# A change to a kernel

A Trainium2 kernel in Tile for eight cores. Each change is traced through the code before it is run; then its result is given, and at the end why.

## The inputs

From the reference program:

~~~python
D_MODEL = 1024
BATCH = 1
SEQ = 1024
DEPTH = 2
GRID_W = 64
CTX_LEN = 256
N_MIXERS = 4
MIX_CONV = 0
MIX_POOL = 1
MIX_MLA = 2
MIX_CHUNK = 3
BRANCH = D_MODEL
EPS = 1e-6
CONV_WIDTH = 31
POOL_WINDOWS = (2, 4, 8, 16)
POOL_GROUP = BRANCH // len(POOL_WINDOWS)
MLA_HEADS = D_MODEL // 128
MLA_NOPE = 128
MLA_ROPE = 64
MLA_V = 128
MLA_Q_RANK = 3 * D_MODEL // 8
MLA_KV_RANK = D_MODEL // 4
MLA_KVC = MLA_KV_RANK + MLA_ROPE
MLA_SCALE = (MLA_NOPE + MLA_ROPE) ** -0.5
ROPE_THETA = 10000.0
Q_BLOCK = 128
CHUNK = 128
CHUNK_GROUPS = 8
CHUNK_GC = BRANCH // CHUNK_GROUPS
kernel_name = 'hybrid_interleaved_diffusion_block'
_drawn_inputs = setup_float32
def setup_float32(seed: int = 0) -> dict:
    key = jax.random.key(0)
    ks = iter(jax.random.split(key, 40))
    def nrm(shape, s):
        return jax.random.normal(next(ks), shape, jnp.float32) * s
    nA, nB, nC, nD = (_n_layers_of(k) for k in range(N_MIXERS))
    D, E = D_MODEL, BRANCH
    HQK = MLA_HEADS * (MLA_NOPE + MLA_ROPE)
    HKV = MLA_HEADS * (MLA_NOPE + MLA_V)
    HV = MLA_HEADS * MLA_V
    return {
        'x': nrm((BATCH, SEQ, D), 1.0),
        'c': nrm((BATCH, D), 1.0),
        'ctx': nrm((BATCH, CTX_LEN, D), 1.0),
        'c_ctx': nrm((D,), 1.0),
        'norm_g': 1.0 + nrm((DEPTH, D), 0.05),
        'w_mod': nrm((DEPTH, D, 3 * D), 0.5 * D ** -0.5),
        'b_mod': nrm((DEPTH, 3 * D), 0.01),
        'cv_w_in': nrm((nA, D, 3 * E), D ** -0.5),
        'cv_dw': nrm((nA, CONV_WIDTH, E), CONV_WIDTH ** -0.5),
        'cv_db': nrm((nA, E), 0.01),
        'cv_ln_g': 1.0 + nrm((nA, E), 0.05),
        'cv_ln_b': nrm((nA, E), 0.01),
        'cv_w_out': nrm((nA, E, D), E ** -0.5),
        'pl_w_in': nrm((nB, D, 2 * E), D ** -0.5),
        'pl_w_grp': nrm((nB, len(POOL_WINDOWS), POOL_GROUP, POOL_GROUP), POOL_GROUP ** -0.5),
        'pl_scale': 1.0 + nrm((nB, E), 0.05),
        'pl_w_out': nrm((nB, E, D), E ** -0.5),
        'ml_w_in': nrm((nC, D, MLA_KVC + MLA_Q_RANK + HV), D ** -0.5),
        'ml_q_norm': 1.0 + nrm((nC, MLA_Q_RANK), 0.05),
        'ml_kv_norm': 1.0 + nrm((nC, MLA_KV_RANK), 0.05),
        'ml_w_uq': nrm((nC, MLA_Q_RANK, HQK), MLA_Q_RANK ** -0.5),
        'ml_w_ukv': nrm((nC, MLA_KV_RANK, HKV), MLA_KV_RANK ** -0.5),
        'ml_nope_norm': 1.0 + nrm((nC, 2, MLA_NOPE), 0.05),
        'ml_rope_norm': 1.0 + nrm((nC, 2, MLA_ROPE), 0.05),
        'ml_w_out': nrm((nC, HV, D), HV ** -0.5),
        'ch_w_in': nrm((nD, D, 3 * E), D ** -0.5),
        'ch_ln_g': 1.0 + nrm((nD, E), 0.05),
        'ch_ln_b': nrm((nD, E), 0.01),
        'ch_w_s': nrm((nD, CHUNK_GROUPS, CHUNK, CHUNK), CHUNK ** -0.5),
        'ch_b_s': 1.0 + nrm((nD, CHUNK, CHUNK_GROUPS), 0.05),
        'ch_w_out': nrm((nD, E, D), E ** -0.5),
    }
def setup_float32(seed=0):
    import zlib
    import numpy as np
    out = dict(_drawn_inputs(seed))
    spreads = {}
    factors = {'norm_g': 3.738,
     'b_mod': 6.801,
     'cv_db': 8.0,
     'cv_ln_g': 8.0,
     'cv_ln_b': 33.185,
     'pl_scale': 6.262}
    for name, (base, spread) in spreads.items():
        noise = np.random.default_rng([zlib.crc32(name.encode()), seed]).standard_normal(out[name].shape)
        drawn = base * np.exp(spread * noise) if base else spread * noise
        out[name] = jnp.asarray(drawn.astype(out[name].dtype))
    for name, factor in factors.items():
        out[name] = (out[name] * factor).astype(out[name].dtype)
    return out
def setup_inputs():
    return {k: jnp.asarray(v).astype(jnp.bfloat16) for k, v in setup_float32(0).items()}
~~~

## The kernel

This version passes the check below.

~~~python
import numpy as np
import ml_dtypes
import concourse.bass as bass
from concourse import mybir
from concourse.libnrt import PhysicalAddress, get_dma_mask_from_physical, logical_to_physical_core_id
BF = mybir.dt.bfloat16
F32 = mybir.dt.float32
ACT = mybir.ActivationFunctionType
ALU = mybir.AluOpType
AX = ("core_a", "core_b", "hbm")
EPS = 1e-6
P = 128
H = 144
def input_shard_spec():
    return {
        "x": (None, AX, None),
        "w_mod": (None, None, AX),
        "b_mod": (None, AX),
        "cv_dw": (None, None, AX),
        "cv_db": (None, AX),
    }
def _consts():
    bf = ml_dtypes.bfloat16
    cm = np.zeros((P, 256), np.float32)
    cm[:, :P] = np.eye(P)
    cm[np.arange(P), P + np.arange(P) % 32] = 1
    L = 1024
    tab = np.zeros((8, P, 544), np.float32)
    for core in range(8):
        t = core * P + np.arange(P)
        for g in range(4):
            h = 1 << g
            tab[core, :, g * P:(g + 1) * P] = 1.0 / (np.minimum(t + h, L) - np.maximum(t - h, 0))
        for w in range(2):
            i = core * P - 8 + 16 * w + np.arange(P)
            tab[core, :, 512 + w] = (i >= 0) & (i < L)
        for i in range(8):
            if core > 0:
                tab[core, (core - 1) * 16 + 8 + i, 514 + i] = 1
            if core < 7:
                tab[core, (core + 1) * 16 + i, 522 + i] = 1
    return cm.astype(bf), tab.reshape(8 * P, 544).astype(bf)
def kernel(tc, ins, outs):
    nc = tc.nc
    out = outs[0]
    cm_np, tab_np = _consts()
    cm_d = nc.inline_tensor(cm_np, name="cmask")
    tab_d = nc.inline_tensor(tab_np, name="ctab")
    G8 = [list(range(8))]
    V, S, T, PL = nc.vector, nc.scalar, nc.tensor, nc.gpsimd
    dma = nc.sync.dma_start
    dma2 = nc.scalar.dma_start
    pools = [tc.tile_pool(name="sb", bufs=1), tc.tile_pool(name="ps", bufs=8, space=bass.MemoryType.PSUM)]
    sb, pp = [p.__enter__() for p in pools]
    def st(shape, dt=BF, name=None, tag=None):
        return sb.tile(shape, dt, name=name, tag=tag or name)
    def ps(dt=F32, name="psb"):
        return pp.tile([P, 512 if dt == F32 else 1024], dt, name=name, tag="ps")
    def after(a, b, sync=False):
        cls = mybir.DependencyClass.Sync if sync else mybir.DependencyClass.NoSync
        tc.add_manual_dep(a.ins, b.ins.name, mybir.DependencyInfo(cls, mybir.DependencyReason.DATA), reason="order")
        return a
    vra = st([30, P], BF, "vra")
    cm = st([P, 256], BF, "cm")
    xo = st([P, 1024], BF, "xo")
    wm = [st([P, 8, 384], BF, f"wm{i}") for i in range(2)]
    wmr = [ins["w_mod"][i].rearrange("(k p) n -> p k n", p=P) for i in range(2)]
    dma(out=xo[:], in_=ins["x"][0])
    dma2(out=cm[:], in_=cm_d[:, :])
    dma2(out=vra[0:8, :], in_=ins["c"][0].rearrange("(k p) -> k p", p=P))
    dma(out=wm[0][:], in_=wmr[0])
    ident = cm[:, 0:P]
    mask = cm[:, P:P + 32]
    ones = st([P, P], BF, "ones")
    V.memset(ones[:], 1.0)
    onesf = st([P, P], F32, "onesf")
    PL.memset(onesf[:], 1.0)
    nhalf = st([P, 2], F32, "nhalf")
    V.memset(nhalf[:], -0.5)
    warm = st([P, 1], BF, "warm")
    S.activation(warm[:], ones[:, 0:1], ACT.Silu)
    dma2(out=vra[8:24, :], in_=ins["norm_g"][:, :].rearrange("a (k p) -> (a k) p", p=P))
    dma2(out=vra[24:30, :], in_=ins["b_mod"][:, :].rearrange("a (m p) -> (a m) p", p=P))
    xe = st([16, 1024], BF, "xe")
    pid = nc.sync.partition_id()
    w0 = st([P, 8, 3, P], BF, "w0")
    wi = ins["cv_w_in"][0].rearrange("(k p) n -> p k n", p=P)
    def load_w0(j):
        return dma(out=w0[:, :, j, :], in_=wi[:, :, bass.ds(pid * P + j * 1024, P)])
    load_w0(1)
    dma(out=xe[0:8, :], in_=ins["x"][0, 0:8, :])
    dma(out=xe[8:16, :], in_=ins["x"][0, 120:128, :])
    vrb = st([32, P], BF, "vrb")
    PL.memset(vrb[:], 0.0)
    dwr = st([31, P], BF, "dwr")
    dma(out=dwr[:], in_=ins["cv_dw"][0])
    dma(out=vrb[0:8, :], in_=ins["cv_ln_g"][0].rearrange("(k p) -> k p", p=P))
    dma(out=vrb[8:16, :], in_=ins["cv_ln_b"][0].rearrange("(k p) -> k p", p=P))
    dma(out=vrb[24:25, :], in_=ins["cv_db"][:, :])
    marks = st([P, 16], BF, "marks")
    nmark = [0]
    def mark():
        n = nmark[0]
        nmark[0] += 1
        return after(PL.memset(marks[0:1, n:n + 1], 0.0), cc.last_trigger)
    xg = [st([P, 8, 2, P], BF, f"xg{i}") for i in range(4)]
    modg = [st([P, 8, 3], F32, f"modg{i}") for i in range(2)]
    edg = st([P, 1024], BF, "edg")
    sgr = st([P, 8, H], BF, "sgr")
    yrx = st([P, 8, H + 4], BF, "yrx")
    V.memset(yrx[:], 1.0)
    yr = yrx[:, :, 2:H + 2]
    shared = xg + modg + [edg, sgr, yrx]
    ctx = tc.collective(replica_groups=G8, shared_outs=[t[:] for t in shared], sems=len(shared) + 4)
    cc = ctx.__enter__()
    sem = {id(t): s for t, s in zip(shared, cc.sems)}
    fsem = cc.sems[len(shared):]
    def gather(dst, src, pat):
        inc = cc.remote_dma_broadcast_einops(dst[:], src, remote_sem=sem[id(dst)], repeat=pat)
        cc.wait_inc(sem[id(dst)], inc, acquire=[dst[:]])
        return mark()
    def a2a(dst, src_tile):
        src = src_tile[:]
        src = bass.AP(src.tensor, src.offset, [list(src.ap[0]), [P, 8], [1, H]])
        view = dst[:, :, 2:H + 2] if dst is yrx else dst[:]
        inc = cc.remote_dma_broadcast_einops(view, src, remote_sem=sem[id(dst)],
                                             rearrange="R p S f -> S p R f")
        cc.wait_inc(sem[id(dst)], inc, acquire=[dst[:]])
        return mark()
    def spin(n, src, dep=None, w=512):
        pj = ps(F32, "pj")
        for _ in range(n):
            r = T.matmul(pj[:, 0:w], ident, src, start=True, stop=True)
            if dep is not None:
                after(r, dep)
        return r
    ss2 = st([P, 2], F32, "ss2")
    ssx = st([P, 1], F32, "ssx")
    junk = st([P, 512], BF, "junk")
    junk2 = st([P, 512], BF, "junk2")
    S.activation(junk[:], xo[:, 0:512], ACT.Square, accum_out=ss2[:, 0:1])
    V.scalar_tensor_tensor(junk2[:], xo[:, 512:1024], 1.0, xo[:, 512:1024], ALU.mult, ALU.mult, accum_out=ss2[:, 1:2])
    V.tensor_tensor(ssx[:], ss2[:, 0:1], ss2[:, 1:2], ALU.add)
    rx = st([P, 1], F32, "rx")
    V.tensor_scalar(rx[:], ssx[:], 1.0 / 1024, EPS, ALU.mult, ALU.add)
    PL.tensor_tensor(rx[:], rx[:], nhalf[:, 0:1], ALU.pow)
    xh = st([P, 1024], BF, "xh")
    xs = st([P, 8, P], BF, "xs")
    def send_x(i):
        c = slice(256 * i, 256 * i + 256)
        V.tensor_scalar(xh[:, c], xo[:, c], rx[:], None, ALU.mult)
        tp = ps(BF, "tp")
        for j in range(2):
            T.transpose(tp[:, j * P:(j + 1) * P], xh[:, (2 * i + j) * P:(2 * i + j + 1) * P], ident)
        (S.copy if i == 1 else V.tensor_copy)(xs[:, 2 * i:2 * i + 2, :].rearrange("p k f -> p (k f)"), tp[:, 0:256])
        return gather(xg[i], xs[:, 2 * i:2 * i + 2, :], "R p k f -> S p R k f")
    cp0 = send_x(0)
    tv = ps(BF, "tv")
    T.transpose(tv[:, 0:30], vra[:, :], ident[0:30, 0:30])
    vec = st([P, 30], F32, "vec")
    V.tensor_copy(vec[:], tv[:, 0:30])
    sc_ = st([P, 8], BF, "silc")
    S.activation(sc_[:], vec[:, 0:8], ACT.Silu)
    mods = [st([P, 3], F32, f"mods{i}") for i in range(2)]
    def mod(i, dep=None):
        pm = ps(F32, "pm")
        for m in range(3):
            for k in range(8):
                r = T.matmul(pm[:, m:m + 1], wm[i][:, k, m * P:(m + 1) * P], sc_[:, k:k + 1], start=k == 0, stop=k == 7)
                if dep is not None:
                    after(r, dep)
        V.tensor_tensor(mods[i][:], pm[:, 0:3], vec[:, 24 + 3 * i:27 + 3 * i], ALU.add)
        gather(modg[i], mods[i][:], "R p m -> S p R m")
    def mod_vec(i, dep=None):
        A = st([P, 8], F32, f"A{i}")
        mg = modg[i][:].rearrange("p r m -> p (r m)")
        a = V.scalar_tensor_tensor(A[:], mg[:, 8:16], 1.0, vec[:, 8 + 8 * i:16 + 8 * i], ALU.add, ALU.mult)
        if dep is not None:
            after(a, dep)
        return A, mg[:, 0:8], mg[:, 16:24]
    mod(0)
    A0, sh0, gt0 = mod_vec(0)
    after(load_w0(0), cp0, True)
    send_x(1)
    send_x(2)
    cp3 = send_x(3)
    after(load_w0(2), cp3, True)
    xT = st([P, 8, H], BF, "xT")
    tp = ps(BF, "tp")
    for k in range(8):
        T.transpose(tp[:, k * P:(k + 1) * P], xo[:, k * P:(k + 1) * P], ident)
    S.copy(xT[:, :, 8:136], tp[:, :].rearrange("p (k f) -> p k f", k=8))
    after(dma(out=wm[1][:], in_=wmr[1]), cp3, True)
    tab = st([P, 544], BF, "tab")
    after(dma(out=tab[:], in_=tab_d[bass.ds(pid * P, P), :]), cp3, True)
    sel = tab[:, 514:530]
    wo0 = st([P, 8, 1024], BF, "wo0")
    wo1 = st([P, 8, 1024], BF, "wo1")
    wpl = st([P, 8, 2048], BF, "wpl")
    wgrp = st([P, 4, 2, 256], BF, "wgrp")
    plsb = st([P, 1024], BF, "plsb")
    wo0r = ins["cv_w_out"][0].rearrange("(k p) n -> p k n", p=P)
    wo1r = ins["pl_w_out"][0].rearrange("(k p) n -> p k n", p=P)
    wplr = ins["pl_w_in"][0].rearrange("(k p) n -> p k n", p=P)
    for hh in range(2):
        s4 = slice(4 * hh, 4 * hh + 4)
        after(dma(out=wo0[:, s4, :], in_=wo0r[:, s4, :]), cp3, True)
    after(dma(out=wgrp[:], in_=ins["pl_w_grp"][0].rearrange("g (c p) n -> p g c n", p=P)), cp3, True)
    after(dma(out=plsb[:], in_=ins["pl_scale"][:, :].broadcast_to([P, 1024])), cp3, True)
    sh0b = st([P, 8], BF, "sh0b")
    V.tensor_copy(sh0b[:], sh0)
    w0s = st([P, 3, 8, P], BF, "w0s")
    def scale_w0(j):
        for k in range(8):
            w = V.tensor_scalar(w0s[:, j, k, :], w0[:, k, j, :], A0[:, k:k + 1], None, ALU.mult)
            if j == 2:
                after(w, bacp)
    bias0 = st([P, 3], F32, "bias0")
    scale_w0(1)
    scale_w0(0)
    onw = st([P, 512], BF, "onw")
    PL.memset(onw[:], 1.0)
    pin = [[ps(F32, "pin") for _ in range(2)] for _ in range(2)]
    def inproj(acc, j, h, i, last=True):
        r = None
        for kk in range(2):
            k = 2 * i + kk
            r = T.matmul(acc[:, :], w0s[:, j, k, :], xg[i][:, 4 * h:4 * h + 4, kk, :], start=k == 0, stop=last and k == 7)
        return r
    def inproj_h(h, i):
        inproj(pin[h][1], 1, h, i)
        r = inproj(pin[h][0], 0, h, i, False)
        if i == 3:
            r = T.matmul(pin[h][0][:, :], dba[:], onw[:], start=False, stop=True)
        return r
    pb0 = ps(F32, "pb0")
    def bias_mm(n, j, dep):
        for k in range(8):
            m = T.matmul(pb0[:, n:n + 1], w0[:, k, j, :], sh0b[:, k:k + 1], start=k == 0, stop=k == 7, skip_group_check=True)
            after(m, dep)
        return m
    for h in range(2):
        r = inproj(pin[h][1], 1, h, 0)
    r = spin(2, xo[:, 0:512], r)
    for h in range(2):
        pin0 = inproj(pin[h][0], 0, h, 0, False)
    pinb = pin0
    for h in range(2):
        inproj_h(h, 1)
    tvb = ps(BF, "tvb")
    after(T.transpose(tvb[:, 0:32], vrb[:, :], ident[0:32, 0:32]), pinb)
    pdw = ps(F32, "pdw")
    for p in range(4):
        for j in range(4):
            m = T.matmul(pdw[32 * p:32 * p + 32, 8 * j:8 * j + 8], dwr[:, 32 * j:32 * j + 32], ident[0:31, p:32:4],
                     start=True, stop=True, tile_position=(0, 32 * p), skip_group_check=True)
            after(m, pinb)
    bias_mm(0, 1, pinb)
    bias_mm(2, 0, pin0)
    for h in range(2):
        inproj_h(h, 2)
    V.tensor_scalar(bias0[:, 0:1], pb0[:, 0:1], 0.5, None, ALU.mult)
    V.tensor_copy(bias0[:, 2:3], pb0[:, 2:3])
    dba = st([P, P], BF, "dba")
    bacp = V.tensor_scalar(dba[:], ident, bias0[:, 2:3], None, ALU.mult)
    vecb = st([P, 32], F32, "vecb")
    V.tensor_copy(vecb[:], tvb[:, 0:32])
    lng, lnb, db = vecb[:, 0:8], vecb[:, 8:16], vecb[:, 24:25]
    dwt = st([P, 4, 8], BF, "dwt")
    S.copy(dwt[:].rearrange("p j q -> p (j q)"), pdw[:, 0:32])
    w4 = st([P, 4, 8, 32], BF, "w4")
    for j in range(4):
        V.tensor_tensor(w4[:, j], dwt[:, j, :].unsqueeze(2).broadcast_to([P, 8, 32]),
                         mask.unsqueeze(1).broadcast_to([P, 8, 32]), ALU.mult)
    for h in range(2):
        lastab = inproj_h(h, 3)
    scale_w0(2)
    bias_mm(1, 2, lastab)
    V.tensor_copy(bias0[:, 1:2], pb0[:, 1:2])
    YW = 1024 + 32
    y4 = st([P, 4, YW], BF, "y4")
    PL.memset(y4[:, :, 0:16], 0.0)
    PL.memset(y4[:, :, 1024:YW], 0.0)
    th = st([P, 1024], BF, "th")
    ygp = st([P, 4 + 1024 + 8], BF, "ygp")
    PL.memset(ygp[:, 0:4], 0.0)
    PL.memset(ygp[:, 1028:1036], 0.0)
    sgp = st([P, 1024 + 16], BF, "sgp")
    ycp = st([P, 1024 + 16], BF, "ycp")
    for t in (sgp, ycp):
        PL.memset(t[:, 0:8], 0.0)
        PL.memset(t[:, 1032:1040], 0.0)
    for h in range(2):
        sl = slice(512 * h, 512 * h + 512)
        lasta = S.activation(th[:, sl], pin[h][1][:, :], ACT.Tanh, scale=0.5, bias=bias0[:, 0:1])
        lastd = V.scalar_tensor_tensor(ygp[:, 4 + 512 * h:516 + 512 * h], th[:, sl], 1.0, pin[h][0][:, :], ALU.add, ALU.mult)
    def rep_mm(acc, j, n0, off, n):
        for p in range(4):
            m = T.matmul(acc[32 * p:32 * p + 32, n0:n0 + n], ident[:, 32 * j:32 * j + 32], ygp[:, off + p:off + p + n],
                         start=True, stop=True, tile_position=(0, 32 * p), skip_group_check=True)
            after(m, lastab)
        return m
    for h in range(2):
        for j in range(4):
            py = ps(F32, "py")
            lastrep = rep_mm(py, j, 0, 1 + 512 * h, 512)
            dst = y4[:, j, 12 + 512 * h:524 + 512 * h]
            if "AAAVVAVA"[4 * h + j] == "A":
                lastcp = after(S.copy(dst, py[:, :]), lasta)
            else:
                lastcv = after(V.tensor_copy(dst, py[:, :]), lastd)
    py = ps(F32, "py")
    for j in range(4):
        lastrep = rep_mm(py, j, 4 * j, 1025, 4)
    lastcv = after(V.tensor_copy(y4[:, :, 1036:1040], py[:, 0:16].rearrange("p (j c) -> p j c", j=4)), lastd)
    pgc = {}
    def gmm(h, ks, dep):
        if h not in pgc:
            pgc[h] = ps(F32, "pgc")
        for k in ks:
            m = T.matmul(pgc[h][:, :], w0s[:, 2, k, :], xg[k // 2][:, 4 * h:4 * h + 4, k % 2, :], start=k == 0, stop=k == 7)
            after(m, dep)
        return m
    def gact(h):
        return after(S.activation(sgp[:, 8 + 512 * h:520 + 512 * h], pgc[h][:, :], ACT.Silu, bias=bias0[:, 1:2]), lastcp)
    mod(1, lastab)
    gather(edg, xe[:], "R p f -> S (R p) f")
    gmm(0, range(4), lastrep)
    for c0, cn in ((0, 480), (480, 272), (752, 272)):
        pc = ps(F32, "pc")
        for q in range(8):
            for j in range(4):
                lastc = T.matmul(pc[32 * j:32 * j + 32, 0:cn], w4[:, j, q, :], y4[:, j, c0 + 4 * q:c0 + 4 * q + cn],
                                 start=q == 0, stop=q == 7, tile_position=(0, 32 * j))
        if c0 == 480:
            yev = V.tensor_scalar(ycp[:, 8 + c0:8 + c0 + cn], pc[:, 0:cn], 0.5, db, ALU.mult, ALU.add)
        else:
            S.activation(ycp[:, 8 + c0:8 + c0 + cn], pc[:, 0:cn], ACT.Identity, scale=0.5, bias=db)
    evm = a2a(yrx, ycp)
    gmm(0, range(4, 8), lastc)
    gact(0)
    gmm(1, range(4), lastc)
    for g in range(4):
        wg = V.tensor_tensor(wgrp[:, g], wgrp[:, g], plsb[:, 256 * g:256 * g + 256].unsqueeze(1).broadcast_to([P, 2, 256]), ALU.mult)
        after(wg, yev)
    idA, idB = ident, cm[:, 112:128]
    def gram(pq, src, k):
        a, b = src[:, k, 0:P], src[:, k, 16:H]
        T.matmul(pq[:, 0:P], a, a, start=k == 0, stop=k == 7, skip_group_check=True)
        return T.matmul(pq[:, P:H], b, src[:, k, P:H], start=False, stop=k == 7, skip_group_check=True)
    ids = st([P, P], BF, "ids")
    V.tensor_scalar(ids[:], ident, 1.0 / 1024, None, ALU.mult)
    def diag_of(pq, dst, add):
        V.scalar_tensor_tensor(junk[:, P:H], pq[:, P:H], 1024 * add, ids[:, 112:128], ALU.add, ALU.mult, accum_out=dst[:, 1:2])
        V.scalar_tensor_tensor(junk[:, 0:P], pq[:, 0:P], 1024 * add, ids[:], ALU.add, ALU.mult, accum_out=dst[:, 0:1])
    val = st([P, 2], F32, "val")
    V.tensor_copy(val[:], tab[:, 512:514])
    def spread(col, dt, name, dep=None, vdep=None, adep=None):
        d = st([P, H], dt, name)
        v = V.tensor_scalar(d[:, 0:P], idA, col[:, 0:1], None, ALU.mult)
        if vdep is not None:
            after(v, vdep)
        r = S.activation(d[:, P:H], idB, ACT.Copy, scale=col[:, 1:2])
        if adep is not None:
            after(r, adep)
        pb = ps(F32, "pb")
        r = T.matmul(pb[:, 0:H], (ones if dt == BF else onesf)[:], d[:], start=True, stop=True)
        if dep is not None:
            after(r, dep)
        return pb[:, 0:H], r
    pgr = ps(F32, "pgr")
    for r in range(8):
        T.matmul(pgr[:, 0:P + 1], yrx[:, r, 2:P + 2], yrx[:, r, 1:P + 2], start=r == 0, stop=r == 7, skip_group_check=True)
        lastgr = T.matmul(pgr[:, P + 1:H + 2], yrx[:, r, 18:H + 2], yrx[:, r, P + 2:H + 3], start=False, stop=r == 7,
                          skip_group_check=True)
    gmm(1, range(4, 8), lastgr)
    g1a = gact(1)
    evg = a2a(sgr, sgp)
    mu = st([P, 2], F32, "mu")
    m2 = st([P, 2], F32, "m2")
    rs = st([P, 2], F32, "rs")
    V.tensor_scalar(mu[:], pgr[:, 0:H + 2:H + 1], 1.0 / 1024, None, ALU.mult)
    V.scalar_tensor_tensor(m2[:], mu[:], 1.0, mu[:], ALU.mult, ALU.mult)
    diag_of(pgr[:, 1:H + 1], rs, 0.0)
    V.tensor_scalar(m2[:], m2[:], EPS, None, ALU.subtract)
    for w in range(2):
        eps = V.tensor_scalar(rs[:, w:w + 1], rs[:, w:w + 1], m2[:, w:w + 1], EPS, ALU.subtract, ALU.max)
    PL.tensor_tensor(rs[:], rs[:], nhalf[:], ALU.pow)
    pmu, pbm = spread(mu, BF, "dmu", None, eps)
    mub = st([P, H], BF, "mub")
    V.tensor_copy(mub[:], pmu)
    spin(4, w0s[:, 0, 0:4, :], pbm)
    u = st([P, 8, H], BF, "u")
    def u_sub(q, E):
        s2 = slice(2 * q, 2 * q + 2)
        return E.tensor_tensor(u[:, s2], yr[:, s2], mub[:].unsqueeze(1).broadcast_to([P, 2, H]), ALU.subtract)
    u_sub(0, V)
    us1 = u_sub(1, V)
    u_sub(2, PL)
    u_sub(3, PL)
    prs, pbr = spread(rs, BF, "drs", None, us1, g1a)
    rsb = st([P, H], BF, "rsb")
    rsc = V.tensor_copy(rsb[:], prs)
    ph = ps(F32, "ph")
    for k in range(8):
        m = T.matmul(ph[:, 16 * k:16 * k + 16], edg[:, k * P:(k + 1) * P], sel, start=True, stop=True)
        after(m, pbr)
    spin(7, w0s[:, 0, 0:4, :], pbr)
    z = st([P, 8, H], BF, "z")
    po = [ps(F32, "po") for _ in range(3)]
    def reg(banks, d, w):
        return banks[d // 3][:, (d % 3) * w:(d % 3 + 1) * w]
    def z_mult(q):
        s2 = slice(2 * q, 2 * q + 2)
        V.tensor_tensor(u[:, s2], u[:, s2], rsb[:].unsqueeze(1).broadcast_to([P, 2, H]), ALU.mult)
        if q % 2:
            for k in (2 * q, 2 * q + 1):
                V.tensor_scalar(u[:, k, :], u[:, k, :], lng[:, k:k + 1], lnb[:, k:k + 1], ALU.mult, ALU.add)
            S.activation(z[:, s2], u[:, s2], ACT.Silu)
        else:
            for k in (2 * q, 2 * q + 1):
                S.activation(z[:, k, :], u[:, k, :], ACT.Silu, scale=lng[:, k:k + 1], bias=lnb[:, k:k + 1])
    def z_gate(q):
        s2 = slice(2 * q, 2 * q + 2)
        zl = (PL if q == 1 else V).tensor_tensor(z[:, s2], z[:, s2], sgr[:, s2], ALU.mult)
        for k in (2 * q, 2 * q + 1):
            for d in range(8):
                T.matmul(reg(po, d, H), wo0[:, k, d * P:(d + 1) * P], z[:, k, :], start=k == 0 and d % 3 == 0, stop=k == 7,
                         skip_group_check=True)
        return zl
    z_mult(0)
    z_mult(1)
    z_gate(0)
    z_mult(2)
    z_gate(1)
    z_mult(3)
    z_gate(2)
    zl = z_gate(3)
    A1, sh1, gt1 = mod_vec(1, zl)
    x1a = st([P, 8, H], BF, "x1a")
    x1n = st([P, 8, P + 4], BF, "x1n")
    after(V.tensor_copy(x1n[:, :, P:P + 1], sh1.unsqueeze(2)), zl)
    ph3 = ph[:, 0:P].rearrange("p (k f) -> p k f", k=8)
    after(V.tensor_copy(xT[:, :, 0:8], ph3[:, :, 0:8]), zl)
    after(V.tensor_copy(xT[:, :, 136:144], ph3[:, :, 8:16]), zl)
    for hh, k0, k1, dep in ((0, 0, 2, evm), (0, 2, 4, evm), (0, 4, 8, evg), (1, 0, 4, evg), (1, 4, 8, evg)):
        after(dma(out=wpl[:, k0:k1, 1024 * hh:1024 * hh + 1024], in_=wplr[:, k0:k1, 1024 * hh:1024 * hh + 1024]), dep, True)
    for hh in range(2):
        s4 = slice(4 * hh, 4 * hh + 4)
        after(dma(out=wo1[:, s4, :], in_=wo1r[:, s4, :]), evg, True)
    x1t = st([P, 8, H], BF, "x1t")
    GW = P + 1
    pv = {g: ps(F32, "pv") for g in (1, 3, 2, 0)}
    pr = ps(F32, "pr")
    def v_mm(g, ks):
        for k in ks:
            for n in range(2):
                c = 2 * g + n
                m = T.matmul(pv[g][:, n * H:(n + 1) * H], wpl[:, k, c * P:(c + 1) * P], x1a[:, k, :],
                             start=k == 0 and n == 0, stop=k == 7, skip_group_check=True)
        return m
    for d in range(8):
        V.scalar_tensor_tensor(x1t[:, d, :], reg(po, d, H), gt0[:, d:d + 1], xT[:, d, :], ALU.mult, ALU.add)
        S.activation(x1a[:, d, :], x1t[:, d, :], ACT.Copy, scale=A1[:, d:d + 1])
        gram(pr, x1t, d)
        if d >= 5:
            for g in (1, 3, 2, 0):
                v_mm(g, (d - 5,))
    for g in (1, 3, 2, 0):
        v_mm(g, (3,))
    r1 = st([P, 2], F32, "r1")
    diag_of(pr, r1, EPS)
    V.tensor_scalar(r1[:, 1:2], r1[:, 1:2], EPS, None, ALU.max)
    PL.tensor_tensor(r1[:], r1[:], nhalf[:], ALU.pow)
    dr1 = st([P, H], F32, "dr1")
    V.tensor_scalar(dr1[:, 0:P], idA, r1[:, 0:1], val[:, 0:1], ALU.mult, ALU.mult)
    V.tensor_scalar(dr1[:, P:H], idB, r1[:, 1:2], val[:, 1:2], ALU.mult, ALU.mult)
    v_mm(1, range(4, 8))
    lastv = v_mm(3, range(4, 8))
    pb1 = ps(F32, "pb1")
    after(T.matmul(pb1[:, 0:H], onesf[:], dr1[:], start=True, stop=True), lastv)
    r1b = st([P, H], BF, "r1b")
    V.tensor_copy(r1b[:], pb1[:, 0:H])
    for g in (2, 0):
        v_mm(g, range(4, 8))
    bias1 = st([P, 8], F32, "bias1")
    sg1 = st([P, 8, P], BF, "sg1")
    vt = st([P, 8, H], BF, "vt")
    s_a = st([P, 8, H], BF, "s_a")
    s_b = st([P, 8, H], BF, "s_b")
    pd = st([P, 8, P], BF, "pd")
    def v_evict(g):
        t2 = slice(2 * g, 2 * g + 2)
        V.tensor_tensor(vt[:, t2], pv[g][:, 0:2 * H].rearrange("p (n f) -> p n f", n=2),
                        r1b[:].unsqueeze(1).broadcast_to([P, 2, H]), ALU.mult)
    def pooled(g):
        t2 = slice(2 * g, 2 * g + 2)
        E = PL if g == 1 else V
        cur, lo, hi, sh = vt, 0, H, 1
        nxt = s_a
        for lev in range(g + 1):
            a = 1 if lev == 0 else sh // 2
            b = 0 if lev == 0 else sh // 2
            lo2, hi2 = lo + a, hi - b
            E.tensor_tensor(nxt[:, t2, lo2:hi2], cur[:, t2, lo2 - a:hi2 - a], cur[:, t2, lo2 + b:hi2 + b], ALU.add)
            cur, nxt = nxt, (s_b if nxt is s_a else s_a)
            lo, hi, sh = lo2, hi2, sh * 2
        E.tensor_tensor(nxt[:, t2, 8:136], cur[:, t2, 8:136],
                        tab[:, g * P:(g + 1) * P].unsqueeze(1).broadcast_to([P, 2, P]), ALU.mult)
        E.tensor_tensor(pd[:, t2], nxt[:, t2, 8:136], vt[:, t2, 8:136], ALU.subtract)
    v_evict(1)
    pooled(1)
    for hh in range(4):
        s2 = slice(2 * hh, 2 * hh + 2)
        V.tensor_tensor(x1n[:, s2, 0:P], x1a[:, s2, 8:136], r1b[:, 8:136].unsqueeze(1).broadcast_to([P, 2, P]), ALU.mult)
    for g in (3, 2, 1, 0):
        pq = ps(F32, "pq")
        for n in range(2):
            c = 2 * g + n
            for k in range(8):
                T.matmul(pq[:, n * GW:(n + 1) * GW], wpl[:, k, 1024 + c * P:1024 + (c + 1) * P], x1n[:, k, 0:GW],
                         start=k == 0, stop=k == 7, skip_group_check=True)
        pq3 = pq[:, 0:2 * GW].rearrange("p (n f) -> p n f", n=2)
        for n in range(2):
            c = 2 * g + n
            S.copy(bias1[:, c:c + 1], pq3[:, n, P:P + 1])
            S.activation(sg1[:, c, :], pq3[:, n, 0:P], ACT.Silu, bias=bias1[:, c:c + 1])
    v_evict(3)
    v_evict(2)
    pooled(3)
    pooled(2)
    v_evict(0)
    pooled(0)
    y1 = st([P, 8, P], BF, "y1")
    for g in (3, 2, 1, 0):
        pw = ps(F32, "pw")
        for n in range(2):
            for c in range(2):
                T.matmul(pw[:, n * P:(n + 1) * P], wgrp[:, g, c, n * P:(n + 1) * P], pd[:, 2 * g + c, :],
                         start=c == 0, stop=c == 1, skip_group_check=True)
        t2 = slice(2 * g, 2 * g + 2)
        V.tensor_tensor(y1[:, t2], pw[:, 0:256].rearrange("p (n f) -> p n f", n=2), sg1[:, t2], ALU.mult)
    fs = st([P, 1024], BF, "fs")
    x2 = st([P, 8, P], BF, "x2")
    def finish_q(q, dep):
        pt = ps(BF, "pt")
        for n in range(2):
            d = 2 * q + n
            t = T.transpose(pt[:, n * P:(n + 1) * P], x2[:, d, :], ident)
            if dep is not None:
                after(t, dep)
        S.copy(fs[:, 256 * q:256 * q + 256], pt[:, 0:256])
    pf = [ps(F32, "pf") for _ in range(4)]
    prev = [None]
    def out_mm(q, ks):
        for n in range(2):
            d = 2 * q + n
            for k in ks:
                r = T.matmul(pf[q][:, n * P:(n + 1) * P], wo1[:, k, d * P:(d + 1) * P], y1[:, k, :],
                             start=n == 0 and k == 6, stop=k == 1, skip_group_check=True)
                if prev[0] is not None:
                    after(r, prev[0])
                prev[0] = r
            if 1 in ks:
                V.scalar_tensor_tensor(x2[:, d, :], pf[q][:, n * P:(n + 1) * P], gt1[:, d:d + 1], x1t[:, d, 8:136], ALU.mult, ALU.add)
        return r
    KA, KB = (6, 7, 4, 5), (2, 3, 0, 1)
    out_mm(0, KA)
    out_mm(1, KA)
    out_mm(0, KB)
    finish_q(0, out_mm(1, KB[0:2]))
    out_mm(1, KB[2:4])
    for q in (2, 3):
        mid = out_mm(q, KA)
        finish_q(q - 1, mid)
        out_mm(q, KB)
    finish_q(3, None)
    for arm in tc.SwitchCoreId([mybir.EngineType.Pool]):
        me = arm.logical % 8
        base = arm.logical - me
        def phys(r):
            return logical_to_physical_core_id(base + r, arm.node_id_4, trn_type="TRN2")
        masks = [get_dma_mask_from_physical(phys(r), phys(0)) for r in range(8)]
        pa = PhysicalAddress.from_phys(phys(0), node_id=arm.node_id_4)
        for q in range(4):
            if me:
                cc.remote_dma(xg[q][:, me].rearrange("p k f -> p (k f)"), fs[:, 256 * q:256 * q + 256], remote_sem=fsem[q],
                              pid=pa.pnc, routing_id=pa.rid, dma_engine_mask=masks[me])
            else:
                cc.wait_inc(fsem[q], sum(bin(m).count("1") for m in masks[1:]), acquire=[xg[q][:]])
    for q in range(2):
        (dma2 if q else dma)(out=out[0, 0:P, 512 * q:512 * q + 512], in_=fs[:, 512 * q:512 * q + 512])
    orow = out[0].rearrange("(r p) n -> p r n", p=P)
    for q in range(4):
        c = slice(256 * q, 256 * q + 256)
        dma(out=orow[:, 1:8, c], in_=xg[q][:, 1:8].rearrange("p r k f -> p r (k f)"))
    ctx.__exit__(None, None, None)
    for p in reversed(pools):
        p.__exit__(None, None, None)
~~~

## The check

Each version is built for the chip and then run in the instruction-level simulator with its race detector on. The run must end, and the outputs must be finite and agree with the reference within bounds. A version can fail by a data race, a semaphore race, a deadlock, NaN or inf, wrong values, a read of memory that it has not written, or a refusal by the build. The simulator fills memory that was never written with NaN and refuses most reads of bytes that still belong to an earlier tile. Tile gives a tile its slot at its first write; tiles of one tag take their slots in the order in which the code first writes them, while other ready work may be reordered; a deadlock over slots is found when the kernel is built.

## Change 1, to the kernel above

~~~diff
--- before.py
+++ after.py
@@ -66,8 +66,7 @@
     wm = [st([P, 8, 384], BF, f"wm{i}") for i in range(2)]
     wmr = [ins["w_mod"][i].rearrange("(k p) n -> p k n", p=P) for i in range(2)]
     dma(out=xo[:], in_=ins["x"][0])
-    dma2(out=cm[:], in_=cm_d[:, :])
-    dma2(out=vra[0:8, :], in_=ins["c"][0].rearrange("(k p) -> k p", p=P))
+    dma(out=cm[:], in_=cm_d[:, :])
     dma(out=wm[0][:], in_=wmr[0])
     ident = cm[:, 0:P]
     mask = cm[:, P:P + 32]
@@ -78,9 +77,10 @@
     nhalf = st([P, 2], F32, "nhalf")
     V.memset(nhalf[:], -0.5)
     warm = st([P, 1], BF, "warm")
-    S.activation(warm[:], ones[:, 0:1], ACT.Silu)
-    dma2(out=vra[8:24, :], in_=ins["norm_g"][:, :].rearrange("a (k p) -> (a k) p", p=P))
-    dma2(out=vra[24:30, :], in_=ins["b_mod"][:, :].rearrange("a (m p) -> (a m) p", p=P))
+    wact = S.activation(warm[:], ones[:, 0:1], ACT.Silu)
+    after(dma2(out=vra[0:8, :], in_=ins["c"][0].rearrange("(k p) -> k p", p=P)), wact)
+    after(dma2(out=vra[8:24, :], in_=ins["norm_g"][:, :].rearrange("a (k p) -> (a k) p", p=P)), wact)
+    after(dma2(out=vra[24:30, :], in_=ins["b_mod"][:, :].rearrange("a (m p) -> (a m) p", p=P)), wact)
     xe = st([16, 1024], BF, "xe")
     pid = nc.sync.partition_id()
     w0 = st([P, 8, 3, P], BF, "w0")
@@ -111,7 +111,7 @@
     V.memset(yrx[:], 1.0)
     yr = yrx[:, :, 2:H + 2]
     shared = xg + modg + [edg, sgr, yrx]
-    ctx = tc.collective(replica_groups=G8, shared_outs=[t[:] for t in shared], sems=len(shared) + 4)
+    ctx = tc.collective(replica_groups=G8, shared_outs=[t[:] for t in shared], sems=len(shared) + 5)
     cc = ctx.__enter__()
     sem = {id(t): s for t, s in zip(shared, cc.sems)}
     fsem = cc.sems[len(shared):]
@@ -170,7 +170,7 @@
                 if dep is not None:
                     after(r, dep)
         V.tensor_tensor(mods[i][:], pm[:, 0:3], vec[:, 24 + 3 * i:27 + 3 * i], ALU.add)
-        gather(modg[i], mods[i][:], "R p m -> S p R m")
+        return gather(modg[i], mods[i][:], "R p m -> S p R m")
     def mod_vec(i, dep=None):
         A = st([P, 8], F32, f"A{i}")
         mg = modg[i][:].rearrange("p r m -> p (r m)")
@@ -178,9 +178,9 @@
         if dep is not None:
             after(a, dep)
         return A, mg[:, 0:8], mg[:, 16:24]
-    mod(0)
+    cpm = mod(0)
     A0, sh0, gt0 = mod_vec(0)
-    after(load_w0(0), cp0, True)
+    after(load_w0(0), cpm, True)
     send_x(1)
     send_x(2)
     cp3 = send_x(3)
@@ -188,7 +188,8 @@
     xT = st([P, 8, H], BF, "xT")
     tp = ps(BF, "tp")
     for k in range(8):
-        T.transpose(tp[:, k * P:(k + 1) * P], xo[:, k * P:(k + 1) * P], ident)
+        lasttp = T.transpose(tp[:, k * P:(k + 1) * P], xo[:, k * P:(k + 1) * P], ident)
+    lasttp = spin(2, xo[:, 0:256], lasttp, 256)
     S.copy(xT[:, :, 8:136], tp[:, :].rearrange("p (k f) -> p k f", k=8))
     after(dma(out=wm[1][:], in_=wmr[1]), cp3, True)
     tab = st([P, 544], BF, "tab")
@@ -240,7 +241,7 @@
             after(m, dep)
         return m
     for h in range(2):
-        r = inproj(pin[h][1], 1, h, 0)
+        r = after(inproj(pin[h][1], 1, h, 0), lasttp)
     r = spin(2, xo[:, 0:512], r)
     for h in range(2):
         pin0 = inproj(pin[h][0], 0, h, 0, False)
@@ -296,23 +297,11 @@
         lastd = V.scalar_tensor_tensor(ygp[:, 4 + 512 * h:516 + 512 * h], th[:, sl], 1.0, pin[h][0][:, :], ALU.add, ALU.mult)
     def rep_mm(acc, j, n0, off, n):
         for p in range(4):
-            m = T.matmul(acc[32 * p:32 * p + 32, n0:n0 + n], ident[:, 32 * j:32 * j + 32], ygp[:, off + p:off + p + n],
-                         start=True, stop=True, tile_position=(0, 32 * p), skip_group_check=True)
-            after(m, lastab)
+            m = T.matmul(acc[32 * p:32 * p + 32, n0:n0 + n], ident[32 * j:32 * j + 32, 32 * j:32 * j + 32],
+                         ygp[32 * j:32 * j + 32, off + p:off + p + n],
+                         start=True, stop=True, tile_position=(32 * j, 32 * p), skip_group_check=True)
+            after(m, order[0])
         return m
-    for h in range(2):
-        for j in range(4):
-            py = ps(F32, "py")
-            lastrep = rep_mm(py, j, 0, 1 + 512 * h, 512)
-            dst = y4[:, j, 12 + 512 * h:524 + 512 * h]
-            if "AAAVVAVA"[4 * h + j] == "A":
-                lastcp = after(S.copy(dst, py[:, :]), lasta)
-            else:
-                lastcv = after(V.tensor_copy(dst, py[:, :]), lastd)
-    py = ps(F32, "py")
-    for j in range(4):
-        lastrep = rep_mm(py, j, 4 * j, 1025, 4)
-    lastcv = after(V.tensor_copy(y4[:, :, 1036:1040], py[:, 0:16].rearrange("p (j c) -> p j c", j=4)), lastd)
     pgc = {}
     def gmm(h, ks, dep):
         if h not in pgc:
@@ -323,23 +312,43 @@
         return m
     def gact(h):
         return after(S.activation(sgp[:, 8 + 512 * h:520 + 512 * h], pgc[h][:, :], ACT.Silu, bias=bias0[:, 1:2]), lastcp)
-    mod(1, lastab)
+    order = [lastab]
+    lastcp = lasta
+    for h in range(2):
+        pys = []
+        for j in range(4):
+            pys.append(ps(F32, "py"))
+            lastrep = rep_mm(pys[j], j, 0, 1 + 512 * h, 512)
+        for j in range(4):
+            dst = y4[:, j, 12 + 512 * h:524 + 512 * h]
+            if "AAAVVAVA"[4 * h + j] == "A":
+                lastcp = after(S.copy(dst, pys[j][:, :]), lasta)
+            else:
+                after(V.tensor_copy(dst, pys[j][:, :]), lastd)
+        if h:
+            py = ps(F32, "py")
+            for j in range(4):
+                lastrep = rep_mm(py, j, 4 * j, 1025, 4)
+            after(V.tensor_copy(y4[:, :, 1036:1040], py[:, 0:16].rearrange("p (j c) -> p j c", j=4)), lastd)
+        order[0] = gmm(0, range(4 * h, 4 * h + 4), lastrep)
+    mod(1, order[0])
     gather(edg, xe[:], "R p f -> S (R p) f")
-    gmm(0, range(4), lastrep)
+    gact(0)
     for c0, cn in ((0, 480), (480, 272), (752, 272)):
         pc = ps(F32, "pc")
         for q in range(8):
             for j in range(4):
                 lastc = T.matmul(pc[32 * j:32 * j + 32, 0:cn], w4[:, j, q, :], y4[:, j, c0 + 4 * q:c0 + 4 * q + cn],
                                  start=q == 0, stop=q == 7, tile_position=(0, 32 * j))
+                after(lastc, order[0])
         if c0 == 480:
             yev = V.tensor_scalar(ycp[:, 8 + c0:8 + c0 + cn], pc[:, 0:cn], 0.5, db, ALU.mult, ALU.add)
         else:
             S.activation(ycp[:, 8 + c0:8 + c0 + cn], pc[:, 0:cn], ACT.Identity, scale=0.5, bias=db)
     evm = a2a(yrx, ycp)
-    gmm(0, range(4, 8), lastc)
-    gact(0)
-    gmm(1, range(4), lastc)
+    g1m = gmm(1, range(8), lastc)
+    g1a = gact(1)
+    evg = a2a(sgr, sgp)
     for g in range(4):
         wg = V.tensor_tensor(wgrp[:, g], wgrp[:, g], plsb[:, 256 * g:256 * g + 256].unsqueeze(1).broadcast_to([P, 2, 256]), ALU.mult)
         after(wg, yev)
@@ -370,12 +379,10 @@
         return pb[:, 0:H], r
     pgr = ps(F32, "pgr")
     for r in range(8):
-        T.matmul(pgr[:, 0:P + 1], yrx[:, r, 2:P + 2], yrx[:, r, 1:P + 2], start=r == 0, stop=r == 7, skip_group_check=True)
+        m = T.matmul(pgr[:, 0:P + 1], yrx[:, r, 2:P + 2], yrx[:, r, 1:P + 2], start=r == 0, stop=r == 7, skip_group_check=True)
+        after(m, g1m)
         lastgr = T.matmul(pgr[:, P + 1:H + 2], yrx[:, r, 18:H + 2], yrx[:, r, P + 2:H + 3], start=False, stop=r == 7,
                           skip_group_check=True)
-    gmm(1, range(4, 8), lastgr)
-    g1a = gact(1)
-    evg = a2a(sgr, sgp)
     mu = st([P, 2], F32, "mu")
     m2 = st([P, 2], F32, "m2")
     rs = st([P, 2], F32, "rs")
@@ -495,7 +502,7 @@
                         r1b[:].unsqueeze(1).broadcast_to([P, 2, H]), ALU.mult)
     def pooled(g):
         t2 = slice(2 * g, 2 * g + 2)
-        E = PL if g == 1 else V
+        E = PL if g < 2 else V
         cur, lo, hi, sh = vt, 0, H, 1
         nxt = s_a
         for lev in range(g + 1):
@@ -508,11 +515,11 @@
         E.tensor_tensor(nxt[:, t2, 8:136], cur[:, t2, 8:136],
                         tab[:, g * P:(g + 1) * P].unsqueeze(1).broadcast_to([P, 2, P]), ALU.mult)
         E.tensor_tensor(pd[:, t2], nxt[:, t2, 8:136], vt[:, t2, 8:136], ALU.subtract)
-    v_evict(1)
-    pooled(1)
     for hh in range(4):
         s2 = slice(2 * hh, 2 * hh + 2)
         V.tensor_tensor(x1n[:, s2, 0:P], x1a[:, s2, 8:136], r1b[:, 8:136].unsqueeze(1).broadcast_to([P, 2, P]), ALU.mult)
+    v_evict(1)
+    pooled(1)
     for g in (3, 2, 1, 0):
         pq = ps(F32, "pq")
         for n in range(2):
@@ -526,11 +533,11 @@
             S.copy(bias1[:, c:c + 1], pq3[:, n, P:P + 1])
             S.activation(sg1[:, c, :], pq3[:, n, 0:P], ACT.Silu, bias=bias1[:, c:c + 1])
     v_evict(3)
+    v_evict(0)
+    pooled(0)
     v_evict(2)
     pooled(3)
     pooled(2)
-    v_evict(0)
-    pooled(0)
     y1 = st([P, 8, P], BF, "y1")
     for g in (3, 2, 1, 0):
         pw = ps(F32, "pw")
@@ -542,58 +549,73 @@
         V.tensor_tensor(y1[:, t2], pw[:, 0:256].rearrange("p (n f) -> p n f", n=2), sg1[:, t2], ALU.mult)
     fs = st([P, 1024], BF, "fs")
     x2 = st([P, 8, P], BF, "x2")
-    def finish_q(q, dep):
+    groups = ((0, 1), (2, 3), (4, 5), (6,), (7,))
+    def finish_q(q, dep=None):
         pt = ps(BF, "pt")
-        for n in range(2):
-            d = 2 * q + n
+        ds = groups[q]
+        for n, d in enumerate(ds):
             t = T.transpose(pt[:, n * P:(n + 1) * P], x2[:, d, :], ident)
             if dep is not None:
                 after(t, dep)
-        S.copy(fs[:, 256 * q:256 * q + 256], pt[:, 0:256])
+        S.copy(fs[:, P * ds[0]:P * (ds[-1] + 1)], pt[:, 0:P * len(ds)])
     pf = [ps(F32, "pf") for _ in range(4)]
+    KA, KB = (6, 7, 4, 5), (2, 3, 0, 1)
     prev = [None]
-    def out_mm(q, ks):
-        for n in range(2):
-            d = 2 * q + n
-            for k in ks:
-                r = T.matmul(pf[q][:, n * P:(n + 1) * P], wo1[:, k, d * P:(d + 1) * P], y1[:, k, :],
-                             start=n == 0 and k == 6, stop=k == 1, skip_group_check=True)
-                if prev[0] is not None:
-                    after(r, prev[0])
-                prev[0] = r
-            if 1 in ks:
-                V.scalar_tensor_tensor(x2[:, d, :], pf[q][:, n * P:(n + 1) * P], gt1[:, d:d + 1], x1t[:, d, 8:136], ALU.mult, ALU.add)
-        return r
-    KA, KB = (6, 7, 4, 5), (2, 3, 0, 1)
-    out_mm(0, KA)
-    out_mm(1, KA)
-    out_mm(0, KB)
-    finish_q(0, out_mm(1, KB[0:2]))
-    out_mm(1, KB[2:4])
-    for q in (2, 3):
-        mid = out_mm(q, KA)
-        finish_q(q - 1, mid)
-        out_mm(q, KB)
-    finish_q(3, None)
-    for arm in tc.SwitchCoreId([mybir.EngineType.Pool]):
+    def out_mm(d, ks):
+        acc = pf[d // 2][:, (d % 2) * P:(d % 2 + 1) * P]
+        for k in ks:
+            r = T.matmul(acc, wo1[:, k, d * P:(d + 1) * P], y1[:, k, :], start=d % 2 == 0 and k == 6, stop=k == 1,
+                         skip_group_check=True)
+            if prev[0] is not None:
+                after(r, prev[0])
+            prev[0] = r
+        if 1 in ks:
+            V.scalar_tensor_tensor(x2[:, d, :], acc, gt1[:, d:d + 1], x1t[:, d, 8:136], ALU.mult, ALU.add)
+    for d in range(4):
+        out_mm(d, KA)
+    for d in range(3):
+        out_mm(d, KB)
+    out_mm(3, KB)
+    finish_q(0, prev[0])
+    out_mm(4, KA + KB)
+    finish_q(1, prev[0])
+    out_mm(5, KA + KB)
+    out_mm(6, KA + KB)
+    finish_q(2, prev[0])
+    out_mm(7, KA)
+    finish_q(3, prev[0])
+    out_mm(7, KB)
+    finish_q(4)
+    orow = out[0].rearrange("(r p) n -> p r n", p=P)
+    def slot(q, r0, r1):
+        ds = groups[q]
+        return xg[min(q, 3)][:, r0:r1, ds[0] % 2:ds[0] % 2 + len(ds)].rearrange("p r k f -> p r (k f)")
+    for arm in tc.SwitchCoreId([mybir.EngineType.Pool, mybir.EngineType.SP]):
         me = arm.logical % 8
         base = arm.logical - me
         def phys(r):
             return logical_to_physical_core_id(base + r, arm.node_id_4, trn_type="TRN2")
         masks = [get_dma_mask_from_physical(phys(r), phys(0)) for r in range(8)]
         pa = PhysicalAddress.from_phys(phys(0), node_id=arm.node_id_4)
-        for q in range(4):
+        for q, ds in enumerate(groups):
+            c = slice(P * ds[0], P * (ds[-1] + 1))
             if me:
-                cc.remote_dma(xg[q][:, me].rearrange("p k f -> p (k f)"), fs[:, 256 * q:256 * q + 256], remote_sem=fsem[q],
+                cc.remote_dma(slot(q, me, me + 1)[:, 0], fs[:, c], remote_sem=fsem[q],
                               pid=pa.pnc, routing_id=pa.rid, dma_engine_mask=masks[me])
             else:
-                cc.wait_inc(fsem[q], sum(bin(m).count("1") for m in masks[1:]), acquire=[xg[q][:]])
-    for q in range(2):
-        (dma2 if q else dma)(out=out[0, 0:P, 512 * q:512 * q + 512], in_=fs[:, 512 * q:512 * q + 512])
-    orow = out[0].rearrange("(r p) n -> p r n", p=P)
-    for q in range(4):
-        c = slice(256 * q, 256 * q + 256)
-        dma(out=orow[:, 1:8, c], in_=xg[q][:, 1:8].rearrange("p r k f -> p r (k f)"))
+                cc.wait_inc(fsem[q], sum(bin(m).count("1") for m in masks[1:]), acquire=[slot(q, 0, 8)])
+        if not me:
+            def own(c):
+                dma(out=out[0, 0:P, c], in_=fs[:, c])
+            def others(q):
+                ds = groups[q]
+                dma(out=orow[:, 1:8, P * ds[0]:P * (ds[-1] + 1)], in_=slot(q, 1, 8))
+            own(slice(0, 512))
+            others(0)
+            others(1)
+            own(slice(512, 1024))
+            for q in (2, 3, 4):
+                others(q)
     ctx.__exit__(None, None, None)
     for p in reversed(pools):
         p.__exit__(None, None, None)
~~~

### Trace

1. Hunks in diff order.
   - `cm` moves to the SP queue. The `vra` loads stay on ACT, NoSync after `wact`.
   - `sems` goes from len+4 to len+5.
   - `mod` returns its mark, and `load_w0(0)` waits for `cpm`.
   - A `spin(2, ..., 256)` is added after the xT transposes (one more "ps" tile), and the first `inproj` gets an order edge.
   - `rep_mm` becomes 32-row matmuls at `tile_position=(32 * j, 32 * p)`. Its loops now hold four `pys` per half, and `gmm(0, ...)` is interleaved.
   - `mod(1)`, `gact(0)`, `gmm(1)`, `gact(1)` and `a2a(sgr, sgp)` move.
   - `pooled(0)` goes to Pool, and the evict order changes.
   - The output projection is regrouped into five groups. The final exchange and output DMAs go into a Pool+SP switch, with output only on core 0.

2. Head loads. Are `cm` and `vra` written before use? `cm` is written whole by `dma(out=cm[:], ...)`. `vra` rows 0:8, 8:24 and 24:30 are all loaded, and the transpose reads 30 rows. `wact` needs only `ones`, which VectorE memsets. No row is left out.

3. `load_w0(0)` on SP waits for `cpm`, a Pool memset after the modg trigger. That needs `mod(0)`, hence `wm[0]` (earlier on SP), `vra` (ACT) and `vec`. Does any of these sit behind `load_w0(0)` on SP? No. `scale_w0(0)` is its consumer and comes later. There is no cycle.

4. Early PSUM slots. The new `pj` is written by two matmuls on `xo[:, 0:256]` with `ident`, has no reader, and is freed after them. `lasttp` is then the last spin. The first `inproj` depends on it only by NoSync on the same engine, and nothing in the spin needs `pin`. This closes.

5. `rep_mm` arithmetic. For j=1, p=2, `ident[32:64, 32:64]` is a 32x32 identity and the moving operand is `ygp[32:64, off+2 : ...]`. Output partitions are 64:96, so row 64+m receives `ygp[32+m, off+2+n]`. The old form, with `ident[:, 32:64]` and K=128, chose the same rows. Values are equal. Operand starts at 0/32/64/96 match the row positions and output starts match the column positions, so the operands are legal.

6. Columns covered. For h=0, off=1: p=3 reads 4..515, which are in the first half of `ygp` plus the pad. For h=1, off=513: it reads up to 513+3+511=1027. The tail at 1025 reads 1025..1031, inside 1036. `y4` gets 12:524, 524:1036 and 1036:1040, with memsets elsewhere (the memset of 1024:1056 comes first). All are written.

7. Row tiles and banks in the main loop. j=0 writes `pys[0]`, j=1 `pys[1]`, j=2 `pys[2]`, j=3 `pys[3]`. Each "ps" tile is one 2 KiB bank (512 fp32), so every bank sees one row tile with four column tiles in separate quadrants. Different column tiles may share a bank. When a slot passes from one `py` tile to another, an evacuating copy lies between its two users. The main loop keeps row tiles apart.

8. The tail does not have that shape: `py = ps(F32, "py")`, then `for j in range(4): lastrep = rep_mm(py, j, 4 * j, 1025, 4)`.
   - j=0: row tile 0 writes columns 0:4 in quadrants 0, 32, 64 and 96 of `py`.
   - j=1: row tile 32 writes columns 4:8 in the same four quadrants.
   - j=3: row tile 96 writes columns 12:16 there.

   So four row tiles write one bank and the same quadrants. Is there a wait between them? Each has only `after(m, order[0])`, which is NoSync and points to an earlier `gmm`. No VectorE read comes before the single copy at the end. Dependency tracking gives two TensorE instructions queue order only.

9. Does queue order suffice? The Trainium skill's PSUM page says different row tiles may not access one PSUM bank at the same time and that software must synchronise them. It reports the collision error measured from 4 fp32 columns per matmul, and these matmuls have exactly 4. Matmuls on different 32-row groups run concurrently, starting about 4 ns apart, per its TensorE page. Between (j=0, p=0) and (j=1, p=0) stand only three more 4-column matmuls. Disjoint columns do not help. In the old code every tail matmul had K=128 and spanned all rows, so this pair did not exist. The suspicion stands as an unordered PSUM bank conflict.

10. Slots in this region. At h=0 the four `pin` banks and `pb0` may be live. `pin[0]` frees after `th`/`ygp` of half 0, and `pb0` after `bias0[:, 1:2]`. Four `pys`, `pgc[0]`, four more `pys` and `py` follow in first-write order. Evictions wait for `lasta` and `lastd`, which need `pin`, `th` and `bias0`. `pgc[0]` lives until `gact(0)`, which needs `lastcp` from the h=1 copies. At most `pgc` plus five `py` are held, under eight. There is no deadlock.

11. `gmm(0, 0..3)` has `start` at k=0, and `gmm(0, 4..7)` finishes it in the same private bank. Reps in between go to other banks, so no zero region is shared. `pgr` is ordered after `g1m`. `g1a` and `evg` are defined before `spread` and the weight loads use them.

12. Exchange order: yrx then sgr on Pool, the same on all cores. Core r sends sgr only after its `gact(1)`, hence after all its reads of `xg`. Another core writes core 0's `xg` only after consuming core 0's sgr data through z, so that reuse is ordered.

13. `pooled(0)` on Pool uses `s_a[:, 0:2]`, disjoint from the other groups. All operands are SBUF, and `vt[:, 0:2]` is written by `v_evict(0)` just before.

14. Output accumulation. d=0 with k=6 starts `pf[0]`. d=1 has no start, and its bits were cleared by d=0's start, so k=6 overwrites. d=4 then d=5, and d=6 then d=7, behave alike. d=4's columns are complete before d=5 begins, and VectorE's read of the bank is serialised by bank tracking. All eight k occur once each, with stop at k=1.

15. Final exchange. Five semaphores serve five groups. Groups 3 and 4 map to `xg[3]` k=0 and k=1 with separate `fsem` entries. For q=4, `ds[0] % 2` = 1 and the width is 1; source columns 896:1024 match. Core 0's output covers rows 0:128 from `fs`, and rows 128:1024 from slots 1:8 after `acquire`. Other cores write no `out`; their earlier writes were partly stale data in misplaced rows, so core 0's result is the meaningful one.

16. Weighing. Values, slots, semaphores and the tail exchange hold on the printed lines. The one rule broken is step 8's: four row tiles in one `py` bank with no sync, present on every schedule. The remaining doubt is whether the detector judges by the rule or by real overlap of such short matmuls. The forecast is a PSUM bank conflict reported as a race.

Verdict before the run: it fails with a data race (chance of passing: 27 in 100).

### Result

The version failed with a data race.

~~~text
concourse.bass_interp.WorkerRaceCondition: Worker process crashed during simulation: 1 (exit code 1), 2 (exit code 1), 3 (exit code 1), 4 (exit code 1), 5 (exit code 1), 6 (exit code 1), 7 (exit code 1), 8 (exit code 1)
Worker 1 raised bass_rust.PsumBankConflict: PSUM bank conflict (core 0): PE WRITE(py_457) and the earlier PE WRITE(py_457) both use PSUM bank 5, partitions 0-31, and nothing orders them: the earlier instruction is PE instruction #314 and engine PE is only synchronized with PE instructions through #256. PSUM collision: two Tensor Engine matmuls from different row tiles (stationary operands at SBUF partitions 0 and 32, tiling mode 32x32) write the same PSUM bank quadrant (partitions 0-31 and 0-31) without ordering. The PE array runs different row tiles of one tiling mode concurrently; on trn2 th [cut]
Prior Instruction I-458 :  PE Matmult wait:S[Activation_88]>=10 out=[dt.float32@py_457_set:[[512, 32], [1, 4]]] in=[dt.bfloat16@ygp_391_set+1025:[[1036, 32], [1, 4]], dt.bfloat16@cm_101_set:[[256, 32], [1, 32]]] start_tensor_calc=True stop_tensor_calc=True tile_size=(32, 32) tile_position=(0, 0) ldweights=False  layer=timed_kernel
Current Instruction I-462 :  PE Matmult out=[dt.float32@py_457_set+4:[[512, 32], [1, 4]]] in=[dt.bfloat16@ygp_391_set+34177:[[1036, 32], [1, 4]], dt.bfloat16@cm_101_set+8224:[[256, 32], [1, 32]]] start_tensor_calc=True stop_tensor_calc=True tile_size=(32, 32) tile_position=(32, 0) ldweights=False  layer=timed_kernel
Prior Instruction Traceback:
File "kernel.py", line 331, in kernel
lastrep = rep_mm(py, j, 4 * j, 1025, 4)
File "kernel.py", line 300, in rep_mm
m = T.matmul(acc[32 * p:32 * p + 32, n0:n0 + n], ident[32 * j:32 * j + 32, 32 * j:32 * j + 32],
~~~

## Trying a fix

Step 8 found it. Both writes are the tail `rep_mm` into `py_457`: I-458 is j=0, row tile 0, column 0; I-462 is j=1, row tile 32, offset +4. One row tile in that bank is enough for the repair; full-height tail matmuls supply it and keep one copy.

~~~diff
--- before.py
+++ after.py
@@ -329,5 +329,9 @@
             py = ps(F32, "py")
             for j in range(4):
-                lastrep = rep_mm(py, j, 4 * j, 1025, 4)
+                for p in range(4):
+                    lastrep = T.matmul(py[32 * p:32 * p + 32, 4 * j:4 * j + 4], ident[:, 32 * j:32 * j + 32],
+                                       ygp[:, 1025 + p:1029 + p], start=True, stop=True,
+                                       tile_position=(0, 32 * p), skip_group_check=True)
+                    after(lastrep, order[0])
             after(V.tensor_copy(y4[:, :, 1036:1040], py[:, 0:16].rearrange("p (j c) -> p j c", j=4)), lastd)
         order[0] = gmm(0, range(4 * h, 4 * h + 4), lastrep)
~~~

The sixteen tail matmuls now span all 128 rows, as in the passing kernel, so no two row tiles meet in `py`; queue order covers the rest. Values, slot count and the copy stay the same. The main loop keeps its 32-row tiles, one bank for each. The remaining risk is a fault hidden behind this one, above all in the five-group exchange inside the Pool and SP switch. Chance of passing: 83 in 100.

The patched version passed the check.

The pass confirms that the fault is gone and that no further one stops the check; the patched version was not run on a chip. The patch cures the fault and adds no wait. It gives up the 32-row form in the sixteen tail matmuls only, while the main loop keeps it. One PSUM tile for each `j` in the tail would be another place to mend, at the price of more slots and copies.

## Why change 1 failed

The deciding rule is in the message and on the Trainium skill's PSUM page: different row tiles of one tiling mode may not write one bank and quadrant unordered. Before the change the same tail loop was protected by K=128, since every matmul spanned all rows. The page measured error 1004 on trn2 at 4 or more fp32 columns per matmul from different row tiles, so a chip is exposed as well; this kernel was not run on one.

The trace in hindsight. The forecast before the run was right, by the true cause. Steps 8 and 9 decided it, and both hold.

One step is partly false. Step 10 says "At most `pgc` plus five `py` are held, under eight". Tiles are first written as four `pys`, `pgc[0]`, four `pys`, `py`, so with copies lagging up to nine `py` plus `pgc` could ask for slots. What avoids deadlock is that the copies of the first four depend, besides the Pool memset of `y4[:, :, 0:16]`, only on their own reps, `lasta` and `lastd`. The patched version keeps this slot order and was built.

The failing run settles the doubt in step 16: the detector judges by the rule, even for 4-column matmuls.

To carry over. When a matmul is changed from full K to smaller row tiles, check every caller of the helper, small tails included, for two row positions writing one PSUM bank and quadrant with only TensorE queue order between them.
